# A change to a kernel

A Trainium2 kernel in raw Bass. Each change is traced through the code before it is run; then its result is given, and at the end why.

## The inputs

From the reference program:

~~~python
D_MODEL = 1024
BATCH = 1
SEQ = 256
DEPTH = 1
HEAD_DIM = 64
RWKV_HEADS = 6
RWKV_W = RWKV_HEADS * HEAD_DIM
D_DECAY_LORA = 64
D_AAA_LORA = 64
D_GATE_LORA = 128
RWKV_SPLITS = (RWKV_W, RWKV_W, RWKV_W, D_DECAY_LORA, D_AAA_LORA, D_GATE_LORA)
RWKV_COLS = sum(RWKV_SPLITS)
GN_EPS = 64e-5
NSA_Q_HEADS = 6
NSA_KV_GROUPS = 2
NSA_Q_PER_KV = NSA_Q_HEADS // NSA_KV_GROUPS
NSA_W = NSA_Q_HEADS * HEAD_DIM
NSA_KV_W = NSA_KV_GROUPS * HEAD_DIM
NSA_N_BRANCH = 3
NSA_SPLITS = (NSA_W,) + (NSA_KV_W,) * 6 + (NSA_Q_HEADS * NSA_N_BRANCH,)
NSA_COLS = sum(NSA_SPLITS)
CMP_LEN = 32
CMP_STRIDE = 16
CMP_HIDDEN = 128
SEL_LEN = 64
SEL_TOPK = 16
WINDOW = 512
Q_BLOCK = 64
FORCED_BONUS = 1e3
NEG_INF = -1e30
S5_GROUPS = 16
S5_CH = 16
S5_W = S5_GROUPS * S5_CH
S5_STATE = 64
DT_MIN = 0.001
DT_MAX = 0.1
D_MIX = RWKV_W + NSA_W + S5_W
N_IN = RWKV_COLS + NSA_COLS + S5_W
D_FF = 2816
CONV_W = 3
PLE_DIM = 256
NORM_EPS = 1e-6
DEPTH_2 = 2
N_POOL_LAYERS = DEPTH_2 // 2
ATTN_BLOCK = 128
def setup_inputs(seed=0):
    out = dict(first_inputs(seed))
    for name, value in second_inputs(seed + 1).items():
        if name != "x":
            out[name + "_2"] = value
    return out
def setup_inputs(seed=0):
    import zlib
    import numpy as np
    out = dict(_drawn_inputs(seed))
    spreads = {}
    factors = {'post_mix_norm': 3.738,
     'pre_ffn_norm': 3.498,
     'post_ffn_norm': 4.765,
     'rw_k_k': 7.73,
     'rw_k_a': 4.228,
     'rw_gn_w': 4.828,
     'rw_gn_b': 4.522,
     'cmp_pe_k': 64.0,
     'cmp_pe_v': 8.0,
     's5_lam_re': 64.0,
     's5_lam_im': 25.6,
     's5_log_dt': 26.544,
     's5_b_re': 36.896,
     's5_b_im': 35.752,
     's5_c_re': 36.808,
     's5_c_im': 36.28,
     'conv_b': 3.578,
     'ple_norm': 8.0,
     'ada_b_2': 3.27,
     'norm1_g_2': 7.089,
     'norm2_g_2': 4.892,
     'pool_scale_2': 3.654,
     'kv_norm_g_2': 8.0,
     'kv_ada_b_2': 8.0,
     'ffn_conv_b_2': 8.0}
    for name, (base, spread) in spreads.items():
        noise = np.random.default_rng([zlib.crc32(name.encode()), seed]).standard_normal(out[name].shape)
        drawn = base * np.exp(spread * noise) if base else spread * noise
        out[name] = __import__('jax').numpy.asarray(drawn.astype(out[name].dtype))
    for name, factor in factors.items():
        out[name] = (out[name] * factor).astype(out[name].dtype)
    return out
~~~

## The kernel

This version passes the check below. Parts that the changes do not touch are left out, as marked.

~~~python
import math
from contextlib import ExitStack
import concourse.bass as bass
from concourse import mybir
F32 = mybir.dt.float32
F32R = mybir.dt.float32r
ALU = mybir.AluOpType
ACT = mybir.ActivationFunctionType
AX = mybir.AxisListType
P = 128
T = 256
D = 1024
KT = D // P
# ... lines 14 to 53 left out
def two_block_kernel(nc, a, out):
    ctx = ExitStack()
    with ctx:
        sems = {}
        def sem(name):
            if name not in sems:
                sems[name] = ctx.enter_context(nc.semaphore(name))
            return sems[name]
# ... lines 62 to 120 left out
        banks = ctx.enter_context(nc.psum_tensor("banks", [P, BANKS, 512], F32))
# ... lines 122 to 191 left out
        hn2_lo, hn2_hi = parts("hn2_lo", 14400, KT, T), parts("hn2_hi", 16448, KT, T)
# ... lines 193 to 267 left out
        split = set()
        for nm, w, n in (("out", w_out, 4), ("pin", a["pool_w_in_2"][0], 4), ("pout", a["pool_w_out_2"][0], 4),
                         ("pleg", a["w_ple_gate"][0], 4), ("kv", a["w_kv_2"], 24), ("dq", a["attn_w_q_2"][0], 12),
                         ("do", a["attn_w_o_2"][0], 4)):
            for i in range(n):
                chunk_src[nm, i] = k256(w, i)
                split.add((nm, i))
        ffn_up = [a["w_up"][0], a["ffn_w_up_2"][0], a["ffn_w_up_2"][1]]
        ffn_down = [a["w_down"][0], a["ffn_w_down_2"][0], a["ffn_w_down_2"][1]]
        for f in range(3):
            for i in range(11):
                for x, nm in enumerate(("ug", "uu")):
                    chunk_src[nm, f, i] = k256(ffn_up[f], 11 * x + i)
                    split.add((nm, f, i))
            for m in range(4):
                for i in range(3):
                    chunk_src["down", f, m, i] = k256(ffn_down[f], m, 8 * i, min(8 * i + 8, FT))
                    split.add(("down", f, m, i))
        chunk_no, split_no = {}, {}
        chunk_landed, chunk_used = {}, {}
        used_at = {}
        def chunk_flat(key):
            n = sum(src.shape[1] * src.shape[2] for src in chunk_src[key])
            s = chunk_no[key] % SLOTS
            if key in early:
                return ring[:, s, 0:n], ring_lo[:, s, 0:n], early_hi[:, early.index(key) % 2, 0:n]
            return (ring[:, s, 0:n], ring_lo[:, s, 0:n],
                    ring_hi[:, (3, 2, 0, 1)[split_no[key] % HI_SLOTS], 0:n] if key in split_no else None)
        def chunk_view(key):
            flat = chunk_flat(key)[0]
            if len(chunk_src[key]) > 1:
                n = chunk_src[key][0].shape[2]
                whole = shaped(flat, KT, 256 // n, n)
                return [whole[:, :, i, :] for i in range(256 // n)]
            return [shaped(flat, *chunk_src[key][0].shape[1:])]
        job_no = {}
        psum_ready = sem("psum_ready")
        bank_free = [sem(f"bank_free{b}") for b in range(BANKS)]
        bank_no = {}
        def bank_of(job):
            return banks[:, bank_no[job], :]
        NORM_ORDER = (0, 1, 2, 4, 3, 5, 6, 7, 8, 9)
        def rs_of(i):
            return rs[:, 4:8] if i == 4 else rs[:, 0:4]
        free_rank = {}
        def given_back(job):
            if job[0] in ("wd", "xs"):
                i = job[1]
                if i in (1, 3):
                    return (sem("h_ready"), KT) if i == 1 else (sem("x_split"), KT * 4)
                if i == 4:
                    return sem("eb_scaled"), KT
# ... lines 320 to 326 stand in the diff
            if job[0] == "uu" and job[1] > 0:
                return sem("act_split"), FT * job[1] + job[2] + 1
            if job[0] == "pg":
                return sem("h_ready"), 2 * KT + job[1] + 1
            if job[0] == "pp":
                return sem("x_split"), KT * 5 + job[1] + 1
            if job[0] == "dt":
                return sem("x_split"), KT * 9 + 2 * job[1] + 2
            if job[0] == "gw":
                return sem("x_split"), KT + 6 + job[1]
            return None
        def freed(job):
            return given_back(job) or (bank_free[bank_no[job]], free_rank[job])
        pieces = []
        for name, src in vecs:
            r, n, k = row0[name], src.shape[0], 0
            while k < n:
                m = min(n - k, P - (r + k) % P)
                pieces.append((r + k, m, src[k:k + m, :]))
                k += m
        soon = [x for x in pieces if x[0] + x[1] <= 3 * P]
        later = [x for x in pieces if x not in soon]
        straddling = [x for x in later if x[0] < 3 * P]
        assert row0["conv_w"] <= 3 * P and not straddling
        soon_total, later_total = 16 * len(soon), 16 * len(later) + 16
        def proj_share(i):
            return (3, 3, 3, 3, 2, 2, 2, 0)[i % 8]
        conv_base = [0, 2 * FT, 3 * FT]
        landed = [sem(f"slot_landed{s}") for s in range(SLOTS)]
        setup_in, small_in = sem("setup_in"), sem("small_in")
        block = ctx.enter_context(nc.Block())
        INV = [("L2", 0, 1, None, 4), ("N2", 1, 0, None, 5), ("L4", 5, 4, None, 6), ("Y1", 4, 7, 7, 8),
               ("T8", 6, 8, 8, 0), ("T8t", 0, None, None, 1), ("Ya", 2, 0, None, 4), ("T16", 1, 4, 0, 5),
               ("T16t", 5, None, None, 6), ("Yb", 3, 5, None, 7), ("T32", 6, 7, 5, 9)]
        def tmat(i):
            return KEEP[3] if i == 9 else TM[i]
        @block.tensor
        def _(pe):
            landed_count = [0] * SLOTS
            current = [None]
            ada_left = list(range(28))
            last_in, ranks, turn_of = {}, [0] * BANKS, [0]
            ADA_BANK = BANKS - 1
            def numbered(job, bank):
                job_no[job] = len(job_no)
                bank_no[job], last_in[bank] = bank, job
                if not given_back(job):
                    ranks[bank] += 1
                    free_rank[job] = ranks[bank]
                current[0] = job
            def emptied(bank):
                if bank in last_in:
                    pe.wait_ge(*freed(last_in[bank]))
            def opened(job):
                if turn_of[0] == ADA_BANK and 0 < len(ada_left) < 28:
                    turn_of[0] = 0
                bank = turn_of[0]
                turn_of[0] = (bank + 1) % BANKS
# ... lines 385 to 400 stand in the diff
                used_at[key] = job_no[current[0]]
                chunk_used[key] = (psum_ready, used_at[key] + 1)
                if key in split or key in early:
                    k, n = KT if key in early else chunk_src[key][0].shape[1], 0
                    n = chunk_flat(key)[0].shape[1] // k
                    return [shaped(part, k, n) for part in chunk_flat(key)[1:]]
                return chunk_view(key)
            def copied(job):
                pe.wait_ge(*freed(job))
            def mm(o, l, r, start=True, stop=True, **k):
                return nc.tensor.matmul(o, l, r, start=start, stop=stop, **k)
            def close(ins, jobs=1):
                ins.then_inc(psum_ready, jobs)
            def turn(job, pieces):
                b, off = opened(job), 0
                for src in pieces:
                    n, m = src.shape[0], src.shape[1]
                    last = nc.tensor.transpose(b[0:m, off:off + n], src, ident[0:n, 0:n])
                    off += n
                close(last)
            def tile(job, key, c0, rhs, part=0, kts=KT, m=P, first=None, n=T):
                b = opened(job)
                w = chunk(key)[part]
                for k in range(kts):
                    if first:
                        first(k)
                    l = w[:, k, c0:c0 + m]
                    last = mm(b[0:m, 0:n], l, rhs[:, k, :], start=(k == 0), stop=(k == kts - 1))
                close(last)
            def three_passes(o, w, x, start, stop):
                (w_lo, w_hi), (x_lo, x_hi) = w, x
                mm(o, w_hi, x_hi, start=start, stop=False)
                mm(o, w_hi, x_lo, start=False, stop=False)
                return mm(o, w_lo, x_hi, start=False, stop=stop)
            def split_tile(job, key, c0, x):
                b = opened(job)
                w = chunk(key)
                for k in range(KT):
                    last = three_passes(b[:, 0:T], [v[:, k, c0:c0 + P] for v in w], [v[:, k, :] for v in x],
                                        k == 0, k == KT - 1)
                close(last)
            def split_rows(job, outs, key, x):
                b = opened(job)
                w = chunk(key)
                for cols_, cut in outs:
                    for k in range(KT):
                        last = three_passes(b[:, cols_], [v[:, k, cut] for v in x], [v[:, k, :] for v in w],
                                            k == 0, k == KT - 1)
                close(last)
            def keep_warm(b, n):
                for _ in range(n):
                    mm(b[:, T:2 * T], zeros[:, 0:P], zeros[:, :], start=False, stop=False, skip_group_check=True)
            def first_tiles(rnd, jobs, x, ks=tuple(range(KT)), warm=9):
                low, high = x
                todo = []
                for job, key, c0 in jobs:
# ... lines 457 to 459 left out
                    todo.append((b[:, 0:T], [v[:, :, c0:c0 + P] for v in chunk(key)]))
                for n, k in enumerate(ks):
                    pe.wait_ge(sem("x_high"), KT * (rnd + 1) + n + 1)
# ... lines 463 to 465 left out
                for t, (b, (_, w_hi)) in enumerate(todo):
                    for n, k in enumerate(ks):
                        if t == 0:
                            pe.wait_ge(sem("x_split"), KT * (rnd + 1) + n + 1)
# ... lines 470 to 482 left out
            def spread(i, scratch=True):
                for x in range(3 if scratch else 0):
                    opened(("xs", i, x))
                b = opened(("wd", i))
# ... lines 487 to 492 left out
            def projection(rnd, name, key, x, ms=None, ks=tuple(range(KT))):
# ... lines 494 to 505 left out
                w = chunk(tiles[7][1])
# ... lines 507 to 518 left out
            def ada(n=1):
                for _ in range(n):
                    if ada_left:
# ... lines 522 to 527 left out
                        for k in range(KT):
                            key = ("ada", i, k // 4)
                            w = chunk(key)[0]
# ... lines 531 to 597 left out
            def compressed_hidden():
                b = opened(("cmq",))
                w1 = [chunk(("cmp", v))[0] for v in range(2)]
# ... lines 601 to 737 left out
            for s in range(2):
# ... lines 739 to 751 left out
                for k, (name, lw, rw, add, dst) in enumerate(INV):
# ... lines 753 to 786 left out
                    if 4 * s + r < 7:
                        b = opened(("H", s, r))
                        for c in range(3):
                            o = b[:, c * P:c * P + P]
                            mm(o, tok4[q, 1, c, :], AU[q, c, 1, :], stop=False)
                            last = mm(o, tok4[q, 2, c, :], tok4[q, 3, c, :], start=False)
                        close(last)
                    if 0 < 4 * s + r < 7:
                        b = opened(("E", s, r))
                        for c in range(3):
                            last = mm(b[:, c * P:c * P + P], AU[q, c, 0, :], tok4[q, 1, c, :])
                        close(last)
                for p in range(2):
                    copied(("Rb", s, p))
                    copied(("Rk", s, p))
                b = opened(("rt", s))
                for p in range(2):
                    for c in range(3):
                        last = mm(b[64 * p:64 * p + 64, c * P:c * P + P], AU[:, c, 0, p * HD:p * HD + HD],
                                  KEEP[1][:, p, c, :])
                close(last)
                for r in range(4):
                    q = 4 * s + r
                    if 0 < q < 7:
                        copied(("E", s, r))
                        copied(("H", 0, 0) if q == 1 else ("st", q - 1))
                        b = opened(("st", q))
                        for c in range(3):
                            o = b[:, c * P:c * P + P]
                            last = mm(o, EB[:, r, c, :], ST[:, q - 1, c, :])
                        close(last)
                b = opened(("ol", s))
                for c in range(3):
                    for p in range(2):
                        last = mm(b[64 * p:64 * p + 64, c * P:c * P + P], AU[:, c, 1, p * HD:p * HD + HD],
                                  KEEP[1][:, p, c, :], start=(c == 0), stop=False, skip_group_check=True)
                for c in range(3):
                    for p in range(2):
                        last = mm(b[64 * p:64 * p + 64, c * P:c * P + P], tok4[:, 3, c, p * HD:p * HD + HD],
                                  KEEP[2][:, p, c, :], start=False, stop=False, skip_group_check=True)
                copied(("st", 3 if s == 0 else 6))
                copied(("rt", s))
                for q in range(max(1, 4 * s), 4 * s + 4):
                    for c in range(3):
                        o = c * P + 32 * (q % 4)
                        last = mm(b[:, o:o + 32], ST[:, q - 1, c, :], W[9][:, c, 32 * q:32 * q + 32],
                                  start=False, stop=(q == 4 * s + 3), skip_group_check=True)
                close(last)
            ada(28)
            for s in range(2):
                copied(("ol", s))
# ... lines 838 to 843 stand in the diff
                pe.wait_ge(sem("gn_sq"), c + 1)
                for s in range(2):
                    o = 2 * (2 * c + s)
                    last = mm(b[:, o:o + 2], zs[:, 3 + c, s * P:s * P + P], head_mean[:, 0::HD])
            close(last)
            ple(1)
            gw_banks = [opened(("gw", c)) for c in range(3)]
            for i in range(2):
                copied(("glu", i))
            for c in range(3):
                copied(("oT", c))
            pe.wait_ge(sem("gn_rec"), 1)
            for c, b in enumerate(gw_banks):
                for s in range(2):
                    for p in range(2):
                        last = mm(b[p * HD:p * HD + HD, s * P:s * P + P],
                                  gn_small[:, 1, c, s, p:p + 1].broadcast_to([P, HD]), ident[:, :])
                close(last)
            projection(0, "out", "out", (hn_lo, hn_hi), (1, sqb), (3, 4, 5, 6, 7, 0, 1, 2))
            ple(2)
            spread(1)
            down_used = [0]
            def ffn(f, first, ms):
                tiles = [((nm, f, 2 * i + x), (nm, f, i), 128 * x) for i in range(FT // 2) for nm in ("ug", "uu")
                         for x in range(2)]
                first_tiles(first, tiles[:4], (hn_lo, hn_hi))
                for t in tiles[4:]:
                    split_tile(*t, (hn_lo, hn_hi))
                for m in range(4):
                    if f == 0 and m == 2:
                        b = opened(("ms", 4))
                        pe.wait_ge(sem("eb_sum"), 1)
                        for s in range(2):
                            last = mm(b[:, s:s + 1], hn[:, 0, s * P:s * P + P], ones_mean[:, 0:1], start=(s == 0),
                                      skip_group_check=True)
                        close(last)
                    if f == 0 and m == 3:
                        spread(4, False)
                    outs = [opened(("down", f, 2 * m + i)) for i in range(2)]
                    if m == 3:
                        current_job = current[0]
                        b_ms = opened(("ms", ms[0]))
                        current[0] = current_job
                    for c in range(3):
                        if m == 3 and c:
                            mean_square_of(ms[0], b_ms, ms[1], (0, 1, 2, 3) if c == 1 else (4, 5))
                        key = ("down", f, m, c)
                        w = chunk(key)
                        n = chunk_src[key][0].shape[1]
                        for i in range(2):
                            for k in range(n):
# ... lines 895 to 919 left out
            def grouped(gq):
                for i in range(2):
                    copied(("pi", 2 * gq + i))
                for s in range(2):
                    b = opened(("pv", gq, s))
                    w = chunk(("pgrp", 0))[0]
# ... lines 926 to 954 left out
            def projections(c):
# ... lines 956 to 961 left out
                for br in range(3):
                    for s in range(2):
                        b = opened(("dv", c, br, s))
                        w = chunk(("kv", 12 + 4 * br + c))
# ... lines 966 to 969 left out
                if c == 0:
                    pe.wait_ge(sem("x_split"), KT * 9)
                for br in range(3):
                    for i in range(2):
                        yield split_tile(("dq", c, br, i), ("dq", 4 * br + c), 128 * i, (hn2_lo, hn2_hi))
# ... lines 975 to 993 left out
                n = 3 * (s + 1)
                src = dsc[:, i % 2, 0:n * P]
                turn(("dp", i, 0), [src[:, k * P:k * P + P] for k in range(3)])
                if s:
                    turn(("dp", i, 1), [src[:, k * P:k * P + P] for k in range(3, 6)])
            def dil_values(i):
                hh, s = i // 2, i % 2
                for x in range(s + 1):
                    copied(("dp", i, x))
                if i % 8 == 0:
                    for br in range(3):
                        for x in range(2):
                            copied(("dv", i // 8, br, x))
                b = opened(("dy", i))
                n = 3 * (s + 1)
                for k in range(n):
                    br, kt = k // (s + 1), k % (s + 1)
                    c = HD * (hh % 4)
                    last = mm(b[:, 0:HD], dpt[:, i % 2, k, :], dv[:, i // 8 % 2, kt, br, c:c + HD], start=(k == 0), stop=(k == n - 1))
                close(last)
            for _ in projections(0):
                pass
            dil_scores(0)
            for i in range(32):
                if i < 31:
                    dil_scores(i + 1)
                if i > 0:
                    dil_values(i - 1)
                dil_turn(i)
                if i % 8 == 0:
                    coming = projections(i // 8 + 1) if i < 24 else iter(())
                for _ in range(proj_share(i)):
                    next(coming, None)
            dil_values(31)
            copied(("dy", 30))
            copied(("dy", 31))
            for j in range(4):
                turn(("dt", j), [dotok[:, s, (2 * j + k) * P:(2 * j + k + 1) * P] for k in range(2) for s in range(2)])
            projection(8, "dw", "do", (hn_lo, hn_hi), (8, hn2))
            ffn(2, 9, (9, hn))
            for s in range(2):
                for f in range(2):
                    for k in range(4):
                        if s == 0:
                            pe.wait_ge(sem("hn_ready"), 4 * f + k + 1)
                    turn(("fin", 2 * s + f), [hn[:, 4 * f + k, s * P:s * P + P] for k in range(4)])
        def taker(eng):
            def take(job):
                eng.wait_ge(psum_ready, job_no[job] + 1)
                return bank_of(job)
            return take
# ... lines 1045 to 1052 stand in the diff
                eng.dma_start(stage[r % P:r % P + m, r // P, :], src).then_inc(signal, 16)
        def small_inputs(eng):
            eng.dma_start(lora_w[0:64, :], a["rw_w2"][0]).then_inc(small_in, 16)
            eng.dma_start(lora_w[64:128, :], a["rw_a2"][0]).then_inc(small_in, 16)
            eng.dma_start(g2_w, a["rw_g2"][0]).then_inc(small_in, 16)
            eng.dma_start(cw2[:, 0, :], a["cmp_w2_k"][0]).then_inc(small_in, 16)
            eng.dma_start(cw2[:, 1, :], a["cmp_w2_k"][0]).then_inc(small_in, 16)
            eng.dma_start(cw2[:, 2, :], a["cmp_w2_v"][0]).then_inc(small_in, 16)
            eng.dma_start(wglu, a["s5_w_glu"][0].rearrange("(k p) n -> p k n", p=P)).then_inc(small_in, 16)
            for ri, nm in enumerate(("s5_b_re", "s5_b_im")):
                eng.dma_start(bfull[:, ri], a[nm][0].rearrange("(j g) n c -> (g n) j c", g=2)).then_inc(small_in, 16)
            for ri, nm in enumerate(("s5_c_re", "s5_c_im")):
                for x in range(2):
                    eng.dma_start(cdup[:, ri, :, HD * x:HD * x + HD],
                                   a[nm][0].rearrange("(f g) c n -> (g c) f n", f=2)).then_inc(small_in, 16)
        @block.sync
        def _(sp):
            sp.dma_start(xtok, a["x"][0].rearrange("(s p) d -> p s d", p=P)).then_inc(setup_in, 16)
            sp.dma_start(ptok, a["p"][0, 0].rearrange("(s p) d -> p s d", p=P)).then_inc(setup_in, 16)
            sp.wait_ge(sem("stage_clear"), 2)
            stage_rows(sp, soon[0::2], sem("soon_in"))
            stage_rows(sp, later[0::2], sem("later_in"))
            order = sorted(chunk_no, key=chunk_no.get)
            for n, key in enumerate(order):
                if n >= SLOTS:
                    sp.wait_ge(*chunk_used[order[n - SLOTS]])
                if n == SLOTS:
                    small_inputs(sp)
                for dst, src in zip(chunk_view(key), chunk_src[key]):
                    sp.dma_start(dst, src).then_inc(landed[n % SLOTS], 16)
            for s in range(2):
                for f in range(2):
                    sp.wait_ge(*freed(("fin", 2 * s + f)))
                    sp.dma_start(out[0, s * P:s * P + P, 512 * f:512 * f + 512],
                                 outt[:, s, 512 * f:512 * f + 512]).then_inc(sem("out_done"), 16)
            sp.wait_ge(sem("out_done"), 64)
        @block.gpsimd
        def _(pool):
            led = Ledger(pool, sem("pool_own"))
            g = nc.gpsimd
            def keep_if(o, op, base, cm, pattern, fill=0.0, signal=None):
                led.settle()
                led.emit(g.affine_select(out=o, in_=o, compare_op=op, fill=fill, base=base, pattern=pattern,
                                         channel_multiplier=cm), signal)
            def on_blocks(o, size, nb, width):
                v = o if width == 1 else o.rearrange("p (b c) -> p b c", b=nb)
                pat = [[-size, nb]] + ([[0, width]] if width > 1 else [])
                neg = [[size, nb]] + ([[0, width]] if width > 1 else [])
                keep_if(v, ALU.is_ge, 0, 1, pat)
                keep_if(v, ALU.is_ge, size - 1, -1, neg)
            led.emit(g.memset(ident[:, :], 0.0), sem("ident_ready"))
# ... lines 1104 to 1151 left out
            while n < T:
# ... lines 1153 to 1155 left out
                for tab, (x, y), op in ((tabC, (tabC, tabS), ALU.subtract), (tabS, (tabS, tabC), ALU.add)):
# ... lines 1157 to 1173 left out
            def turned_in(j):
                w = s5w[:, j % 2]
                pool.wait_ge(*freed(("bu", j)))
                led.emit(g.tensor_tensor(w[:, 2, 0, :], w[:, 0, 0, :], w[:, 1, 1, :], ALU.add))
                led.emit(g.tensor_tensor(w[:, 2, 1, :], w[:, 0, 1, :], w[:, 1, 0, :], ALU.subtract), sem("s5_in"))
            turned_in(0)
            for j in range(8):
# ... lines 1181 to 1187 left out
                led.emit(g.tensor_tensor(w[:, 4, 1, :], w[:, 0, 1, :], w[:, 1, 0, :], ALU.add), sem("s5_states"))
# ... lines 1189 to 1204 left out
            def low_parts(keys):
                for key in keys:
                    raw, low, high = chunk_flat(key)
                    pool.wait_ge(sem("hi_ready"), split_no[key] + 1)
                    led.emit(g.tensor_tensor(low, raw, high.bitcast(F32), ALU.subtract), sem("lo_ready"))
            order = sorted(split_no, key=split_no.get)
# ... lines 1211 to 1217 left out
        def _(dve):
# ... lines 1219 to 1222 left out
            def modulation_before(job):
                while ada_jobs and job_no[ada_jobs[0]] < job_no[job]:
                    b = shaped(take0(ada_jobs.pop())[:, 0:112], 4, 28)
                    led.emit(v.tensor_tensor(mod[:, :].rearrange("p (i m) -> p m i", m=4), b,
                                             cols("ada_b", 112).rearrange("p (i m) -> p m i", m=4), ALU.add), *freed(("adc",)))
# ... lines 1228 to 1245 left out
            MUL, ADD, SUB = ALU.mult, ALU.add, ALU.subtract
            def low_part(n, low, x, high):
                dve.wait_ge(sem("x_high"), KT + n + 1)
                tt(low, x, high.bitcast(F32), SUB, sem("x_split"))
# ... lines 1250 to 1255 left out
            def norm_scale(i):
                placed(("ms", i))
                rec(rs_of(i)[:, 2:4], rs_of(i)[:, 0:2], sem("rs_small"))
                return take(("wd", i))[:, 0:T], norm_slots(i)
            def scaled_parts(i, gain, rnd, high, low, signal, shift=None, slots=None):
                wide, x = slots or norm_scale(i)
                n = len(x)
                for step in range(KT + n - 1):
                    if step < KT:
                        k = step
                        if k >= n:
                            dve.wait_ge(sem("x_split"), KT * (rnd + 1) + k - n + 1)
                        stt(x[k % n], h[:, k, :], gain(k), wide, MUL, MUL, signal)
                    if step >= n - 1:
                        k = step - n + 1
                        y = x[k % n]
                        dve.wait_ge(sem("x_high"), KT * (rnd + 1) + k + 1)
                        if shift is None:
                            tt(low[:, k, :], y, high[:, k, :].bitcast(F32), SUB, sem("x_split"))
                        else:
                            stt(low[:, k, :], y, mod[:, shift + k:shift + k + 1], high[:, k, :].bitcast(F32), ADD, SUB,
                                sem("x_split"))
                return wide, x
# ... lines 1279 to 1291 left out
            scaled_parts(0, lambda k: col("pre_mix", k), -1, hn_hi, hn_lo, sem("x_scaled"),
                         slots=(take(("wd", 0))[:, 0:T], norm_slots(0)))
# ... lines 1294 to 1555 left out
            for s in range(2):
# ... lines 1557 to 1572 left out
                for name, _l, _r, add, to in INV:
                    b = take((name, s, 0))
                    if add is None:
                        copy(tmat(to)[:, 0], three(b), *freed((name, s, 0)))
                    else:
                        tt(tmat(to)[:, 0], three(b), tmat(add)[:, 0], ADD, *freed((name, s, 0)))
                        b = take((name, s, 1))
                        tt(tmat(to)[:, 1], three(b), tmat(add)[:, 1], ADD, *freed((name, s, 1)))
# ... lines 1581 to 1627 left out
            def add_normed(i, gain, y):
                wide, x = norm_scale(i)
                scaled = []
                for k in range(KT + 1):
                    if k < KT:
                        if k >= 3:
                            dve.wait_ge(sem("h_ready"), k - 2)
                        stt(x[k % 3], y[:, k, :], col(gain, k), wide, MUL, MUL)
# ... lines 1636 to 1639 left out
            def add_normed_split(i, gain, y, rnd, high, low):
                wide, x = norm_scale(i)
                scaled = []
                for k in range(KT + 2):
                    if k < KT:
                        if k >= 3:
                            dve.wait_ge(sem("x_split"), KT * (rnd + 1) + k - 2)
                        stt(x[k % 3], y[:, k, :], col(gain, k), wide, MUL, MUL)
# ... lines 1648 to 1651 left out
                    if k >= 2:
                        dve.wait_ge(sem("h_copied"), k - 1)
                        tt(low[:, k - 2, :], x[(k - 2) % 3], high[:, k - 2, :].bitcast(F32), SUB, sem("x_split"))
            def ffn(f):
                W0, B0, n = (row0["conv_w"], row0["conv_b"], 44) if f == 0 else \
                    (row0["fconv_w"] + 66 * (f - 1), row0["fconv_b"] + 22 * (f - 1), 22)
                def in_psum(j):
                    return bank_of(("ug", f, j))[:, T:2 * T] if f == 0 else bank_of(("uu", f, j))[:, 0:T]
# ... lines 1660 to 1701 left out
            def modulated(i, n, rnd, low, high, shift, **k):
                return scaled_parts(i, lambda k: gsc[:, 8 * n + k:8 * n + k + 1], rnd, high, low, sem("x_scaled"), shift, **k)
# ... lines 1704 to 1715 left out
            for br, low in ((1, 3), (2, 15)):
                m = bdist[:, br, :, :]
                led.emit(v.tensor_scalar(m.bitcast(mybir.dt.int32), dint.bitcast(mybir.dt.int32), low, None,
                                         ALU.bitwise_and))
            settle()
            for br in (1, 2):
                m = bdist[:, br, :, :]
                ts(m, m.bitcast(mybir.dt.int32), 1.0, ALU.min, FAR, MUL)
            settle()
            for br in (1, 2):
                tt(bdist[:, br, :, :], bdist[:, br, :, :], dist[:, :, :], ALU.max)
            wide, _ = norm_scale(4)
            for k in range(KT):
                stt(eb[:, k, :], eb[:, k, :], col("ple_norm", k), wide, MUL, MUL, sem("eb_scaled"))
            add_normed_split(3, "post_ffn", yb, 2, hn_hi, hn_lo)
            dve.wait_ge(sem("h_copied"), KT)
            settle()
            gated = []
            for m in range(KT + 1):
                if m < KT:
                    dve.wait_ge(sem("pg_act"), m + 1)
                    g = bank_of(("pg", m))[:, 0:T]
                    stt(g, g, 1.0, eb[:, m, :], ADD, MUL)
                    gated.append((g, led.count["dve_own"]))
                if m:
                    g, n = gated[m - 1]
                    own_done(n)
                    stt(h[:, m - 1, :], g, 0.5, h[:, m - 1, :], MUL, ADD, sem("h_ready"))
            modulated(5, 0, 3, hn_lo, hn_hi, 0)
            def grouped(gq):
                b = take(("pv", gq, 1))
                copy(pv[:, 1, gq * T:gq * T + T], b[:, 0:T], *freed(("pv", gq, 1)))
            def pooled(m):
                dve.wait_ge(sem("pp_scaled"), m + 1)
                low_part(32 + m, eT_lo[:, m, :], bank_of(("pp", m))[:, T:2 * T], eT_hi[:, m, :])
            grouped(0)
            grouped(1)
            for m in range(4):
                pooled(m)
            grouped(2)
            pooled(4)
            pooled(5)
            grouped(3)
            pooled(6)
            pooled(7)
            for m in range(8):
                b = take(("po", m))
                stt(h[:, m, :], b[:, 0:T], mc(0, 2, m), h[:, m, :], MUL, ADD, *freed(("po", m)))
            settle()
            modulated(6, 1, 5, hn_lo, hn_hi, 24)
# ... lines 1766 to 1772 stand in the diff
                nk = P * (s + 1)
                if i >= 2:
                    dve.wait_ge(psum_ready, job_no["dp", i - 2, s] + 1)
                for job, brs in (("da", (0, 1)), ("db", (2,))):
                    b = take((job, i))
                    for br in brs:
                        last = br != 0
                        o = T * (br % 2)
                        stt(dsc[:, u, br * nk:br * nk + nk], bdist[:, br, s, 0:nk], -float(slopes48[16 * br + hh]),
                            b[:, o:o + nk], MUL, ADD, *(freed((job, i)) if last else (None, None)))
                settle()
                led.emit(v.tensor_reduce(dst[:, i % 4, 0:1], dsc[:, u, 0:3 * nk], AX.X, ALU.max, negate=True),
                         sem("dil_max"))
            def dil_out(i):
                hh, s, u = i // 2, i % 2, i % 2
                if s:
                    b = take(("dp", i, 1))
                    if i >= 2:
                        dve.wait_ge(psum_ready, job_no["dy", i - 2] + 1)
                    copy(dpt[:, u, 3:6, :], three(b), *freed(("dp", i, 1)))
                dve.wait_ge(sem("dil_probs"), i + 1)
                rec(dst[:, i % 4, 2:3], dst[:, i % 4, 1:2])
                settle()
                b = take(("dy", i))
                ts(dotok[:, s, HD * hh:HD * hh + HD], b[:, 0:HD], dst[:, i % 4, 2:3], MUL,
                   signal=freed(("dy", i))[0], value=freed(("dy", i))[1])
            dil_bias(0)
            for i in range(32):
                if i < 31:
                    dil_bias(i + 1)
                dil_out(i)
            for m in range(8):
                dve.wait_ge(sem("x_high"), KT * 9 + m // 2 * 2 + 2)
                low_part(64 + m, hn_lo[:, m, :], take(("dt", m // 2))[:, (m % 2) * T:(m % 2) * T + T], hn_hi[:, m, :])
            for m in range(8):
                b = take(("dw", m))
                stt(h[:, m, :], b[:, 0:T], mc(1, 2, m), h[:, m, :], MUL, ADD, *freed(("dw", m)))
            settle()
            modulated(8, 4, 9, hn_lo, hn_hi, 72)
            ffn(2)
            settle()
            wide, _ = norm_scale(9)
            for k in range(KT):
                stt(hn[:, k, :], h[:, k, :], col("final", k), wide, MUL, MUL, sem("hn_ready"))
            for s in range(2):
                b = take(("fin", 2 * s))
                copy(outt[:, s, 0:512], b, *freed(("fin", 2 * s)))
        @block.scalar
        def _(act_):
            led = Ledger(act_, sem("act_own"))
# ... lines 1823 to 1831 left out
            split_order = sorted(split_no, key=split_no.get)
# ... lines 1833 to 1863 left out
                af(x_hi, x, ACT.Identity, sem("x_high"), **k)
# ... lines 1865 to 1880 left out
            def high_parts(i, n, high, bias=lambda k: None, slots=None):
                x = slots or norm_slots(i)
                for k in range(KT):
                    act_.wait_ge(sem("x_scaled"), KT * n + k + 1)
# ... lines 1885 to 2016 left out
            for s in range(2):
# ... lines 2018 to 2021 left out
                for name, _l, _r, add, dst_ in INV:
                    if add is not None:
# ... lines 2024 to 2037 left out
            for c in range(3):
                af(zs[:, c, :], bank_of(("gm", c))[:, 0:T], ACT.Identity, *freed(("gm", c)))
# ... lines 2040 to 2045 left out
            for c in range(3):
                act_.wait_ge(sem("mix_rw"), c + 1)
                high_part(hn_hi[:, c, :], bank_of(("gw", c))[:, 0:T])
# ... lines 2049 to 2056 left out
            def modulate(i, n, high, sh, slots=None):
                high_parts(i, n, high, lambda k: mod[:, sh + k:sh + k + 1], slots)
            def ffn(f):
# ... lines 2060 to 2068 left out
                def gated(j):
                    reach(("uu", f, j))
                    t = ct[:, j % 2, 0, :]
                    if f == 0:
                        act_.wait_ge(sem("conv_done"), j + 1)
                        af(bank_of(("ug", f, j))[:, T:2 * T], t, ACT.Gelu_apprx_tanh, sem("gate_act"))
# ... lines 2075 to 2094 left out
            ffn(0)
            act_.wait_ge(psum_ready, job_no["uu", 0, FT - 1] + 1)
            for k in range(0, KT, 2):
                af(hn[:, k:k + 2, :], eb[:, k:k + 2, :], ACT.Square, sem("eb_squares"))
            out_squares([("down", 0, m) for m in range(4)], yb)
            root(4)
            out_squares([("down", 0, m) for m in range(4, 8)], yb, 4)
            root(3)
            x = norm_slots(3)
            for k in range(KT):
                act_.wait_ge(sem("h_ready"), 8 + k + 1)
                high_part(hn_hi[:, k, :], x[k % 3])
                af(h[:, k, :], x[k % 3], ACT.Identity, sem("h_copied"))
            for m in range(8):
                b = take(("pg", m))
                af(b[:, 0:T], b[:, 0:T], ACT.Tanh, sem("pg_act"), scale=0.5)
            squares(hn, h_at(2))
            root(5)
            modulate(5, 2, hn_hi, 0)
            def pool_in(m):
                b = take(("pi", m))
                af(pu[:, m, :], b[:, 0:T], ACT.Identity, *freed(("pi", m)))
            def grouped(gq):
                b = take(("pv", gq, 0))
                af(pv[:, 0, gq * T:gq * T + T], b[:, 0:T], ACT.Identity, *freed(("pv", gq, 0)))
            def pooled(m):
                b = take(("pp", m))
                high_part(eT_hi[:, m, :], b[:, 0:T], scale=col("pool_scale", m))
                af(b[:, T:2 * T], b[:, 0:T], ACT.Identity, sem("pp_scaled"), scale=col("pool_scale", m))
            for m in range(5):
                pool_in(m)
            grouped(0)
            pool_in(5)
            grouped(1)
            for m in (0, 1):
                pooled(m)
            pool_in(6)
            for m in (2, 3):
                pooled(m)
            grouped(2)
            pool_in(7)
            for m in (4, 5):
                pooled(m)
            grouped(3)
            for m in (6, 7):
                pooled(m)
            squares(hn, lambda k: gone(("po", k)))
            root(6)
            modulate(6, 3, hn_hi, 24)
            ffn(1)
            squares(hn, lambda k: gone(("down", 1, k)))
# ... lines 2146 to 2152 stand in the diff
                    for i in range(2):
                        b = take(("dk", c, br, i))
                        yield af(dk[:, u, 2 * br + i, :], b[:, 0:T], ACT.Identity, *freed(("dk", c, br, i)))
                for br in range(3):
                    for s in range(2):
                        b = take(("dv", c, br, s))
                        yield af(dv[:, u, s, br, :], b[:, 0:T], ACT.Identity, *freed(("dv", c, br, s)))
                for br in range(3):
                    for i in range(2):
                        b = take(("dq", c, br, i))
                        yield af(dq[:, u, 2 * br + i, :], b[:, 0:T], ACT.Identity, *freed(("dq", c, br, i)),
                                 scale=0.125)
            for _ in projected(0):
                pass
            def dil_exp(i):
                s, u = i % 2, i % 2
                n = 3 * P * (s + 1)
                reach(("db", i))
                act_.wait_ge(sem("dil_max"), i + 1)
                af(dsc[:, u, 0:n], dsc[:, u, 0:n], ACT.Exp, sem("dil_probs"), bias=dst[:, i % 4, 0:1],
                   accum_out=dst[:, i % 4, 1:2])
            dil_exp(0)
            for i in range(32):
                b = take(("dp", i, 0))
                if i >= 2:
                    act_.wait_ge(psum_ready, job_no["dy", i - 2] + 1)
                af(dpt[:, i % 2, 0:3, :], shaped(b[:, 0:384], 3, P), ACT.Identity, *freed(("dp", i, 0)))
                if i < 31:
                    dil_exp(i + 1)
                if i % 8 == 0:
                    coming = projected(i // 8 + 1) if i < 24 else iter(())
                for _ in range(proj_share(i)):
                    next(coming, None)
            for j in range(4):
                b = take(("dt", j))
                for k in range(2):
                    high_part(hn_hi[:, 2 * j + k, :], b[:, k * T:k * T + T])
            squares(hn2, lambda k: gone(("dw", k)))
            root(8)
            modulate(8, 6, hn_hi, 72)
            ffn(2)
            squares(hn, lambda k: gone(("down", 2, k)))
            root(9)
            for s in range(2):
                b = take(("fin", 2 * s + 1))
                af(outt[:, s, 512:1024], b, ACT.Identity, *freed(("fin", 2 * s + 1)))
_INS = ['x', 'p', 'pre_mix_norm', 'post_mix_norm', 'pre_ffn_norm', 'post_ffn_norm', 'w_in', 'w_out', 'shift_mu',
        'rw_w0', 'rw_w2', 'rw_a0', 'rw_a2', 'rw_g2', 'rw_k_k', 'rw_k_a', 'rw_r_k', 'rw_gn_w', 'rw_gn_b', 'cmp_pe_k',
        'cmp_pe_v', 'cmp_w1_k', 'cmp_w2_k', 'cmp_w1_v', 'cmp_w2_v', 's5_lam_re', 's5_lam_im', 's5_log_dt', 's5_b_re',
        's5_b_im', 's5_c_re', 's5_c_im', 's5_d', 's5_w_glu', 'w_up', 'conv_w', 'conv_b', 'w_down', 'w_ple', 'ple_norm',
# ... lines 2203 to 2220 left out
~~~

## The check

Each version is built for the chip and then run in the instruction-level simulator with its race detector on. The run must end, and the outputs must be finite and agree with the reference within bounds. A version can fail by a data race, a semaphore race, a deadlock, NaN or inf, wrong values, a read of memory that it has not written, or a refusal by the build. The simulator fills memory that was never written with NaN and refuses most reads of bytes that still belong to an earlier tile.

## Change 1, to the kernel above

~~~diff
--- before.py
+++ after.py
@@ -320,7 +320,7 @@
                 if i == 9:
                     return sem("hn_ready"), KT
                 if i == 7:
-                    return sem("x_split"), KT * (9 if job[0] == "wd" else 8)
+                    return sem("x_split"), KT * (8 if job in (("xs", 7, 0), ("xs", 7, 1)) else 9)
                 return sem("x_split"), KT * {0: 1, 2: 3, 5: 5, 6: 7, 8: 11}[i]
             if job[0] == "ug" and job[1] == 0:
                 return sem("act_split"), job[2] + 1
@@ -385,16 +385,22 @@
                 emptied(bank)
                 numbered(job, bank)
                 return banks[:, bank, :]
-            def chunk(key):
+            begun = set()
+            def in_turn(key):
                 if key not in chunk_no:
                     slot = len(chunk_no) % SLOTS
                     chunk_no[key] = len(chunk_no)
                     landed_count[slot] += 16 * len(chunk_src[key])
                     chunk_landed[key] = (landed[slot], landed_count[slot])
+                    if key in split:
+                        split_no[key] = len(split_no)
+            def chunk(key):
+                if key not in begun:
+                    in_turn(key)
+                    begun.add(key)
                     if key in early:
                         pe.wait_ge(sem("early_lo"), early.index(key) + 1)
                     elif key in split:
-                        split_no[key] = len(split_no)
                         pe.wait_ge(sem("lo_ready"), split_no[key] + 1)
                     else:
                         pe.wait_ge(*chunk_landed[key])
@@ -838,6 +844,8 @@
             for c in range(3):
                 b = opened(("gm", c))
                 close(mm(b[:, 0:T], head_center[:, :], zs[:, c, :]))
+            for i in range(4):
+                in_turn(("out", i))
             ple(0)
             b = opened(("gv",))
             for c in range(3):
@@ -1045,8 +1053,8 @@
         def norm_slots(i):
             if ("xs", i, 0) not in job_no:
                 return []
-            return [bank_of(("xs", i, x))[:, 0:T] for x in range(3)]
-        second_slot = [bank_of(("wd", 7))[:, T:2 * T]]
+            return [bank_of(("xs", i, x))[:, 0:T] for x in range(2 if i == 7 else 3)]
+        second_slots = [bank_of(("xs", 7, 2))[:, 0:T], bank_of(("wd", 7))[:, T:2 * T]]
         SMALL = 16 * 13
         def stage_rows(eng, some, signal):
             for r, m, src in some:
@@ -1766,7 +1774,7 @@
             ffn(1)
             settle()
             wide, _ = modulated(7, 2, 6, hn_lo, hn_hi, 96)
-            modulated(7, 3, 7, hn2_lo, hn2_hi, 48, slots=(wide, second_slot))
+            modulated(7, 3, 7, hn2_lo, hn2_hi, 48, slots=(wide, second_slots))
             slopes48 = dilated_slopes(48)
             def dil_bias(i):
                 hh, s, u = i // 2, i % 2, i % 2
@@ -2146,7 +2154,7 @@
             root(7)
             modulate(7, 4, hn_hi, 96)
             reach(("dk", 0, 2, 0))
-            modulate(7, 5, hn2_hi, 48, second_slot)
+            modulate(7, 5, hn2_hi, 48, second_slots)
             def projected(c):
                 u = c % 2
                 for br in range(3):
~~~

### Trace

1. The diff, hunk by hunk.
- Hunk 1, `given_back`, i == 7: ("xs",7,0) and ("xs",7,1) stay freed at `x_split` 64; ("xs",7,2) moves from 64 to 72; ("wd",7) stays at 72.
- Hunk 2: `chunk` is split; `in_turn` sets `chunk_no`, `landed_count`, `chunk_landed`, `split_no`; the waits on `early_lo`, `lo_ready`, `landed` stay at first use through `begun`.
- Hunk 3: ("out",0..3) are numbered before `ple(0)`; touches `ring`, `ring_lo`, `ring_hi` slots and the sync DMA order.
- Hunk 4: `norm_slots(7)` drops to two banks; `second_slots` is bank ("xs",7,2) columns 0:256 plus bank ("wd",7) columns 256:512.
- Hunks 5, 6: the second norm-7 round on VectorE and ScalarE takes `second_slots`.

2. First round of norm 7, `modulated(7, 2, 6, ...)`: rnd 6, base KT*7 = 56, now n = 2, steps 0..8. Step 0: stt into x[0]. Step 1: stt into x[1], then low k=0 waits `x_high` 57 and raises `x_split` to 57. Step 2: k=2 waits `KT * (rnd + 1) + k - n + 1` = 57, rewrites x[0]; low k=1 waits `x_high` 58. Step 7: k=7 waits 62 (low k=5), writes x[1]. Step 8: low k=7, `x_split` 64. Each rewrite follows the low read of that slot, which followed ScalarE's read through `x_high`. ScalarE's `high_parts` takes `x = slots or norm_slots(i)`, the same two banks. Both banks are last read at 63 and 64, so 64 frees them.

3. Second round, `modulated(7, 3, 7, hn2_lo, hn2_hi, 48, slots=(wide, second_slots))`: base 64, n = 2. x[0] is X, the bank of ("xs",7,2); x[1] is the upper half of Wd, the bank of ("wd",7). `wide` is `take(("wd", i))[:, 0:T]`, the lower half of Wd, read by every stt on 128 partitions. The last lows raise `x_split` to 71 (X) and 72 (Wd); hunk 1 frees both at 72 = KT*9, which matches `pe.wait_ge(sem("x_split"), KT * 9)` before the dq tiles. Each slot is written by an stt before any read, so nothing unwritten is read. One PSUM tensor input per stt, fp32 PSUM output: legal.

4. Before the change this round had n = 1: step k did stt into Wd upper, then waited `x_high` 65+k before the low, so VectorE touched Wd only while ScalarE was done with it. That serialisation is the thing the new n = 2 may remove. Is Wd now touched by two engines at once?

5. VectorE by hand, new code:
- step 0: stt reads Wd[0:256], writes X; signals `x_scaled` (ScalarE base KT*5 = 40, so 41).
- step 1: stt reads Wd[0:256], writes Wd[256:512], `x_scaled` 42. Then wait `x_high` 65, low k=0 reads X, `x_split` 65.
- step 2: wait `x_split` 64+2-2+1 = 65, then stt k=2 reads `wide` = Wd[0:256], writes X. Then wait `x_high` 66.
ScalarE: k=0 waits `x_scaled` 41, reads X, `x_high` 65. k=1 waits `act_.wait_ge(sem("x_scaled"), KT * n + k + 1)` = 42, reads x[1] = Wd[256:512], `x_high` 66.

6. Ordering of ScalarE k=1 (read of Wd upper) against VectorE stt k=2 (read of Wd lower). The stt needs only `x_split` 65, which follows `x_high` 65, ScalarE's k=0. VectorE's wait on `x_high` 66 comes after the stt in program order. ScalarE k=1 needs only `x_scaled` 42. After `x_high` 65 both streams run free: ScalarE starts k=1 at once, VectorE does a 256-element low and then the stt. No semaphore links the two Wd accesses in either direction. The same pair recurs at k=3 with stt k=4 (waits 67, ScalarE k=2) and k=5 with stt k=6 (waits 69). At k=7 no stt follows, only low k=6 on X.

7. Is read against read at disjoint columns a fault? The Trainium skill, PSUM — Partial Sum Buffer, states that any two of TensorE, ScalarE and VectorE on one bank and quadrant at once raise a collision, reads against reads and disjoint columns included, and that guarding must go by bank, not by address. Both accesses span all four quadrants of Wd. Lines 1885 onward (the body of `high_parts`) are left out; the printed wait is the only gate shown, and `scaled_parts` holds no wait that would put stt k=2 after `x_high` 66. This is an unordered bank conflict on every schedule.

8. Bank X in the same round: ScalarE k=2 reads X after `x_scaled` 43; VectorE then does low k=1 (Wd), stt k=3 (Wd in, Wd out, after `x_split` 66), and low k=2 on X after `x_high` 67. X is clean, and stt k=3 on Wd follows ScalarE k=1 through low k=1.

9. Does holding X until 72 deadlock? ScalarE runs `reach(("dk", 0, 2, 0))` before the second round. With 8 banks, spread(7) takes b..b+3 (three xs, wd). dk jobs (0,0,0),(0,0,1),(0,1,0),(0,1,1) take b+4..b+7; ("dk",0,2,0) takes b, freed at 64; ("dk",0,2,1) takes b+1, freed at 64. ("dv",0,0,0) takes b+2 = X and waits 72, which comes from VectorE needing only ScalarE's `x_high` 65..72. `reach` needs only jobs before ("dk",0,2,0), issued before that wait. Lines 956 to 961 are left out; on the printed job order no cycle forms.

10. Hunk 2. `begun` keeps one wait per key, at first use; `split_no` follows `chunk_no` order among split keys as before. `early` keys are tested first in `chunk`; the printed `split` names are out, pin, pout, pleg, kv, dq, do, ug, uu, down, and none of the early list is shown to overlap. `used_at` and `chunk_used` are still set on every `chunk` call, so the sync table holds an entry for each out key.

11. Hunk 3. Sync now loads out 0..3 before the chunks of `ple(0)` and `ple(1)`, with `sp.wait_ge(*chunk_used[order[n - SLOTS]])`. A cycle would need a ple chunk at index n whose n − SLOTS is an out key, used only in `projection(0, "out", ...)` after `ple(1)`. With c chunks taken by `ple(0)` and `ple(1)`, that needs 4 + c > SLOTS. SLOTS, the body of `ple` and the ScalarE split order (lines 1833 to 1863) are left out, so this stays open. The out keys keep the same `split_no` unless ple chunks are split; no "ple" key other than "pleg" is in `split`.

12. Weighing. Steps 2, 3, 8, 9 and 10 close. Step 11 is an open possibility of deadlock that the printed lines cannot show. Steps 5 to 7 give a definite unordered pair: ScalarE reading Wd[256:512] for k=1 while VectorE's stt k=2 reads `wide` in Wd[0:256], repeated three times, which the old one-slot loop excluded. The forecast is a PSUM bank conflict in the second norm-7 round; the doubt left is whether the detector flags a read-read pair at disjoint columns, in which case the version would likely pass.

Verdict before the run: it fails with a data race (chance of passing: 33 in 100).

### Result

The version failed with a data race.

~~~text
PsumBankConflict: PSUM bank conflict (core 0): DVE READ(banks) and the earlier Activation READ(banks) both use PSUM bank 3, partitions 0-31, and nothing orders them: the earlier instruction is Activation instruction #557 and engine DVE is only synchronized with Activation instructions through #556.
Prior Instruction I-17021 : ACT Activation wait:S[x_scaled]>=42 out=[dt.float32r@hn2_hi_set+256:[[2048, 128], [1, 256]]] in=[dt.float32@banks_set+1792:[[4096, 128], [1, 256]], dt.float32@mod_set+49:[[112, 128], [1, 1]], 1, 0] func=ActivationFunctionType.Identity  update:S[x_high]++1
Current Instruction I-14702 : DVE TensorScalarPtr wait:S[x_split]>=65 out=[dt.float32@banks_set+1024:[[4096, 128], [1, 256]]] in=[dt.float32@h_set+512:[[2048, 128], [1, 256]], dt.float32@gsc_set+26:[[40, 128], [1, 1]], dt.float32@banks_set+1536:[[4096, 128], [1, 256]]] op0=AluOpType.mult reverse0=False op1=AluOpType.mult reverse1=False apply_transpose=False is_tensor_scalar_addr=False is_scalar_tensor_tensor=True is_tensor_tensor_scan=False negate_second_output=False  update:S[x_scaled]++1
~~~

## Trying a fix

Steps 5 to 7 found it. ScalarE's k = 1 read is `banks_set+1792`, `x_scaled` 42; VectorE's k = 2 `wide` read is `banks_set+1536`, `x_split` 65. Both are bank 3. Even-k stts need `x_high` 64 + k first; waiting keeps both slots and bank releases.

~~~diff
--- before.py
+++ after.py
@@ -1274,4 +1274,6 @@
                         if k >= n:
                             dve.wait_ge(sem("x_split"), KT * (rnd + 1) + k - n + 1)
+                            if slots and n == 2 and k % 2 == 0:
+                                dve.wait_ge(sem("x_high"), KT * (rnd + 1) + k)
                         stt(x[k % n], h[:, k, :], gain(k), wide, MUL, MUL, signal)
                     if step >= n - 1:
~~~

The stts for k = 2, 4 and 6 now wait for `x_high` 66, 68 and 70, after ScalarE's Wd reads. Those reads need only `x_scaled` 42, 44 and 46, already raised, so no cycle forms. Odd stts meet ScalarE only on bank X. No count or bank changes. The failing run reached norm 7, beyond the out projection of step 11. A later fault in the dilated part could still be hidden, but looks unlikely. Chance of passing: 90 in 100.

The patched version passed the check.

The run confirms that the pair was the fault and that no second one lay behind it in this check; the patched version was not run on a chip. The patch cures the fault with the order that slots sharing a bank with `wide` need. It gives up the overlap of ScalarE's odd-k reads with the next even-k stt. One sentence of the try is wrong: an odd-k stt does not meet ScalarE on bank X. It reads and writes only the bank of Wd, while ScalarE can then be reading only X, so the two share no bank. Both slots, the bank releases and the early numbering of the out chunks stay.

## Why change 1 failed

The rule comes from the Trainium skill, PSUM — Partial Sum Buffer: two engines on one bank and quadrant at once collide, read against read and disjoint columns included.

The original kernel used the same half-bank with one slot. There stt k waited for `x_split` 64+k, which followed ScalarE's read for k−1.

On a chip (not run), the page leads one to expect status 1004 and mostly wrong data where the two reads overlap in time; near the edge of the overlap it reports wrong data even without the error.

The trace in hindsight. The forecast was right, and steps 5 to 7 decided it.

The message settles the doubt of step 12: the detector flags reads at disjoint columns of one bank. The deadlock left open in step 11 is absent from the patched version, which keeps `in_turn` and the early numbering of the out chunks and ran to its end.

Step 7 rested on the left-out body of `high_parts`, step 9 on the left-out start of `projections`, and step 11 on the unseen SLOTS and `ple`. The message's banks 2 and 3 match the adjacency assumed in step 9.

To carry over. When a change deepens a VectorE/ScalarE pipeline over PSUM slots, list the bank of every operand, including shared read-only ones such as a scale row. Check that each access by one engine, read or write, is ordered against the other engine's accesses to the same bank and 32-partition quadrant, not only to the same columns.
